# A change to a kernel

A Trainium2 kernel in raw Bass. Each change is traced through the code before it is run; then its result is given, and at the end why.

## The inputs

From the reference program:

~~~python
D_MODEL = 1024
BATCH = 1
SEQ = 256
DEPTH = 2
HEAD_DIM = 64
N_HEADS_A = 4
N_HEADS_B = 4
N_HEADS_C = 4
N_HEADS_D = 4
WA = N_HEADS_A * HEAD_DIM
WB = N_HEADS_B * HEAD_DIM
WC = N_HEADS_C * HEAD_DIM
WD = N_HEADS_D * HEAD_DIM
MIX_WIDTH = WA + WB + WC + WD
DIFF_HALF = HEAD_DIM // 2
Q_BLOCK = 128
MOBA_BLOCK = 256
MOBA_TOPK = 3
DSA_Q_RANK = 128
DSA_KV_RANK = 128
IDX_HEADS = 4
IDX_DIM = 64
DSA_TOPK_MAX = 256
T5_BUCKETS = 32
T5_MAX_DIST = 128
N_BIAS_HEADS = N_HEADS_A + N_HEADS_B + N_HEADS_D
D_FF = 2816
CONV_WIDTH = 3
EPS = 1e-6
NEG = -1e30
SPLIT_SIZES = (WA, WA, WA,
               WB, WB, WB,
               WC, WC, WC, N_HEADS_C, WC,
               DSA_Q_RANK, DSA_KV_RANK, IDX_DIM, IDX_HEADS)
IN_COLS = sum(SPLIT_SIZES)
kernel_name = "hybrid_parallel_heads_diff_moba_fox_dsa_convffn"
_drawn_inputs = setup_inputs
def setup_inputs(seed: int = 0) -> dict:
    key = jax.random.key(seed)
    ks = jax.random.split(key, 20)
    f32 = jnp.float32
    def nrm(k, shape, scale):
        return jax.random.normal(k, shape, f32) * scale
    return {
        "x": nrm(ks[0], (BATCH, SEQ, D_MODEL), 1.0),
        "c": nrm(ks[1], (BATCH, D_MODEL), 1.0),
        "w_ada": nrm(ks[2], (DEPTH, D_MODEL, 6 * D_MODEL), D_MODEL ** -0.5),
        "b_ada": nrm(ks[3], (DEPTH, 6 * D_MODEL), 0.02),
        "norm1_gain": 1.0 + nrm(ks[4], (DEPTH, D_MODEL), 0.02),
        "w_in": nrm(ks[5], (DEPTH, D_MODEL, IN_COLS), D_MODEL ** -0.5),
        "f_bias": 2.0 + nrm(ks[6], (DEPTH, N_HEADS_C), 0.5),
        "diff_lambda": nrm(ks[7], (DEPTH, 4, DIFF_HALF), 0.1),
        "diff_subln_gain": 1.0 + nrm(ks[8], (DEPTH, HEAD_DIM), 0.02),
        "w_dq_up": nrm(ks[9], (DEPTH, DSA_Q_RANK, WD), DSA_Q_RANK ** -0.5),
        "w_didx_q": nrm(ks[10], (DEPTH, DSA_Q_RANK, IDX_HEADS * IDX_DIM), DSA_Q_RANK ** -0.5),
        "w_dkv_up": nrm(ks[11], (DEPTH, DSA_KV_RANK, 2 * WD), DSA_KV_RANK ** -0.5),
        "w_out": nrm(ks[12], (DEPTH, MIX_WIDTH, D_MODEL), MIX_WIDTH ** -0.5),
        "t5_table": nrm(ks[13], (T5_BUCKETS, N_BIAS_HEADS), 0.5),
        "norm2_gain": 1.0 + nrm(ks[14], (DEPTH, D_MODEL), 0.02),
        "w_ffn_up": nrm(ks[15], (DEPTH, D_MODEL, 2 * D_FF), D_MODEL ** -0.5),
        "ffn_conv_w": nrm(ks[16], (DEPTH, CONV_WIDTH, 2 * D_FF), CONV_WIDTH ** -0.5),
        "ffn_conv_b": nrm(ks[17], (DEPTH, 2 * D_FF), 0.02),
        "w_ffn_down": nrm(ks[18], (DEPTH, D_FF, D_MODEL), D_FF ** -0.5),
        "final_gain": 1.0 + nrm(ks[19], (D_MODEL,), 0.02),
    }
def setup_inputs(seed=0):
    import zlib
    import numpy as np
    out = dict(_drawn_inputs(seed))
    spreads = {}
    factors = {'norm1_gain': 4.199,
     'diff_lambda': 3.941,
     'diff_subln_gain': 7.942,
     'norm2_gain': 2.919,
     'ffn_conv_b': 3.515,
     'final_gain': 2.887}
    for name, (base, spread) in spreads.items():
        noise = np.random.default_rng([zlib.crc32(name.encode()), seed]).standard_normal(out[name].shape)
        drawn = base * np.exp(spread * noise) if base else spread * noise
        out[name] = __import__('jax').numpy.asarray(drawn.astype(out[name].dtype))
    for name, factor in factors.items():
        out[name] = (out[name] * factor).astype(out[name].dtype)
    return out
~~~

## The kernel

This version passes the check below. Parts that the changes do not touch are left out, as marked.

~~~python
import math
from contextlib import ExitStack
import concourse.bass as bass
import numpy as np
from concourse import mybir
F32 = mybir.dt.float32
F32R = mybir.dt.float32r
ACT = mybir.ActivationFunctionType
ALU = mybir.AluOpType
AX = mybir.AxisListType
P = 128
EPS = 1e-6
BIG = 1e30
TAKEN = -3e38
D_MODEL, SEQ, DEPTH, D_FF = 1024, 256, 2, 2816
HEAD, HALF, HEADS = 64, 32, 4
GROUP = HEADS * HEAD
KT = D_MODEL // P
TT = SEQ // P
UC = 256
FT = D_FF // P
STEPS = FT // 2
BUCKETS, T5_MAX = 32, 128
TOPK = min(256, SEQ // 4)
REPEAT = 32
C_FC = 9 * GROUP
IN_COLS = C_FC + HEADS + GROUP + 2 * P + HEAD + HEADS
TAIL = IN_COLS - C_FC
T_GC, T_LAT = HEADS, HEADS + GROUP
T_KIDX = T_LAT + 2 * P
T_WIDX = T_KIDX + HEAD
IN_UNITS = [("tail", 512, TAIL - 512), ("tail", 256, 256), ("tail", 0, 256)]
NARROW = TAIL - 512
IN_UNITS += [(what, g, UC) for g in range(3) for what in "qkv"]
NI = len(IN_UNITS)
NO = D_MODEL // UC
PER_LAYER = NI + NO + 3 * STEPS
RAW = 3
MAPS = [(0, h, c) for h in range(4) for c in range(2)] + [(g, h, 0) for g in (1, 3, 2) for h in range(4)]
TURNS = [0, 1, 3, 2]
OUT_K = [k for g in TURNS for k in (2 * g, 2 * g + 1)]
NM = len(MAPS)
NV = 4 * HEADS
def first_map(v):
    return 2 * v if v < HEADS else v + HEADS
def sum_slot(m):
    g, h, comp = MAPS[m]
    return (comp if g == 0 else (m - HEADS) // HEADS % 2, h)
SCALE = [HALF ** -0.5, HEAD ** -0.5, HEAD ** -0.5, HEAD ** -0.5]
# ... lines 50 to 52 left out
VROWS = [64 + 2 * FT, 4 * FT, 2 * FT + KT]
def bucket_rows():
    y = np.arange(384)
    dist = SEQ - 1 - y
    exact = BUCKETS // 2
    d = np.maximum(dist, 0)
    ratio = np.maximum(d, 1).astype(np.float32) / np.float32(exact)
    large = exact + (np.log(ratio) / np.float32(math.log(T5_MAX / exact)) * np.float32(BUCKETS - exact)).astype(np.int32)
    bucket = np.where(d < exact, d, np.minimum(large, BUCKETS - 1))
    rows = np.zeros((BUCKETS + 1, 384), np.float32)
    rows[bucket, y] = dist >= 0
    rows[BUCKETS] = dist < 0
    return rows
NA = 6 * D_MODEL // UC
SETUP_ADA = NA // 3
PAIR_FROM = [SETUP_ADA, NA // 2]
PAIR_TO = NA - 4
GAP_PAIRS = {1: [(0, PAIR_TO), (0, PAIR_TO + 2)], 2: [(1, SETUP_ADA), (1, SETUP_ADA + 2)],
             3: [(1, PAIR_TO), (1, PAIR_TO + 2)]}
GAP_BANKS = {1: (5, 6), 2: (3, 2), 3: (5, 6)}
GAP_BANK = {p: b for n in GAP_PAIRS for p, b in zip(GAP_PAIRS[n], GAP_BANKS[n])}
MLP_STEPS = [(2, 4, 6, 8), ()]
LAG = 2
def mlp_ada(l, j):
    if j not in MLP_STEPS[l]:
        return []
    first = 2 * MLP_STEPS[l].index(j)
    return [("ada", l + 1, u) for u in (first, first + 1)]
def gap_units(n):
    return [("ada", l, u + half) for l, u in GAP_PAIRS.get(n, []) for half in range(2)]
def pair_units(l, u):
    return (u // 2, u // 2 + SETUP_ADA // 2) if l == 0 and u < SETUP_ADA else (u, u + 1)
# ... lines 85 to 104 left out
    at = [0]
    def values(vs):
        for v in vs:
            s.append(("values", v))
            if v % 4 == 3:
                s.append(("heads", v // 4))
            if v == 3:
                s.append(("subln", 0))
            if v == 5:
                s.append(("subln_end", 0))
    def mix():
        if unmixed:
            s.append(("mix", unmixed.pop()))
# ... lines 118 to 130 left out
    def split(i):
        s.extend([("split_hi", i), ("split_lo", i)])
    def choice():
        s.append(choose.pop(0))
    def pair():
        s.append(late[0])
    def pair_turn():
        s.append(("pair_turn",) + late.pop(0)[1:])
# ... lines 139 to 155 left out
    def first_half(i):
        s.append(("unit", i, 0, KT // 2))
    def second_half(i):
        s.extend([("unit", i, KT // 2, KT), ("evac", i)])
# ... lines 160 to 251 left out
def trunk(nc, x, c, w_ada, b_ada, norm1_gain, w_in, f_bias, diff_lambda, diff_subln_gain, w_dq_up,
          w_didx_q, w_dkv_up, w_out, t5_table, norm2_gain, w_ffn_up, ffn_conv_w, ffn_conv_b,
          w_ffn_down, final_gain, buckets, out):
    DIRECT = direct_units()
    DSLOTS = 4
# ... lines 257 to 259 left out
    with ExitStack() as ctx:
        def sb(name, shape, dt=F32):
            return ctx.enter_context(nc.sbuf_tensor(name, shape, dt))
        def sem(name):
            return ctx.enter_context(nc.semaphore(name))
        bank = [ctx.enter_context(nc.psum_tensor(f"bank{i}", [P, 512], F32)) for i in range(8)]
        raw = [sb(f"raw{i}", [P, KT * UC]) for i in range(RAW)]
        w_hi = [sb(f"w_hi{i}", [P, KT * UC], F32R) for i in range(RAW)]
        w_lo = [sb(f"w_lo{i}", [P, KT * UC], F32R) for i in range(RAW)]
        direct = [sb(f"direct{i}", [P, KT * UC]) for i in range(DSLOTS)]
        xT = sb("xT", [P, KT, SEQ])
        act_hi = sb("act_hi", [P, KT, SEQ], F32R)
        act_lo = sb("act_lo", [P, KT, SEQ], F32R)
        mlp_hi = sb("mlp_hi", [P, 2, SEQ], F32R)
        mlp_lo = sb("mlp_lo", [P, 2, SEQ], F32R)
        qkT = sb("qkT", [P, 4, 2, 2, SEQ])
        qiT = sb("qiT", [P, 2, SEQ])
        kiT = sb("kiT", [P, SEQ])
        v_sb = sb("v_sb", [P, 4, TT, GROUP])
# ... lines 279 to 284 left out
        vec = sb("vec", [P, DEPTH, 384])
# ... lines 286 to 290 left out
        mean_w = sb("mean_w", [P, 1])
        ones = sb("ones", [P, P])
        minus_half = sb("minus_half", [P, TT])
        root = sb("root", [P, TT])
        upto = sb("upto", [P, SEQ])
        one = sb("one", [P, 1])
# ... lines 297 to 316 left out
        toeplitz = nc.dram_tensor("toeplitz", (3 * HEADS, REPEAT, 384), F32, kind="Internal").ap()
# ... lines 318 to 326 left out
        conv = work[:, 0:1024].rearrange("p (w f t) -> p w f t", w=2, f=2)
        silu = work[:, 1024:1536].rearrange("p (f t) -> p f t", f=2)
        prod = work[:, 1536:2048].rearrange("p (f t) -> p f t", f=2)
        wide = work[:, 0:KT * SEQ].rearrange("p (k t) -> p k t", k=KT)
# ... lines 331 to 360 left out
        front_hi = sem("front_hi")
        front_lo = sem("front_lo")
        hi_done = sem("hi_done")
        lo_done = sem("lo_done")
        unit_used = sem("unit_used")
        direct_used = sem("direct_used")
        ada_summed = sem("ada_summed")
        ada_scaled = sem("ada_scaled")
        pool_scaled = sem("pool_scaled")
        ada_added = sem("ada_added")
        mod_ready = sem("mod_ready")
        mod_done = sem("mod_done")
        ada_rows = sem("ada_rows")
# ... lines 374 to 379 left out
        ms_inv = sem("ms_inv")
# ... lines 381 to 426 left out
        conv_read = sem("conv_read")
# ... lines 428 to 435 left out
        dve_own = sem("dve_own")
        def unit_no(l, i):
            return PER_LAYER * l + i
        def vector_rows(l, t):
            return 2 * FT if (l, t) == (1, 2) else VROWS[t]
        def wait_raw(eng, n):
            eng.wait_ge(raw_in[n % RAW], 16 * (n // RAW + 1))
        def wait_used(eng, a):
            if DIRECT[a][1:] in sum_no and DIRECT[a][0] == "ada":
                eng.wait_ge(ada_summed, sum_no[DIRECT[a][1:]] + 1)
            else:
                eng.wait_ge(direct_used, product_no[DIRECT[a]] + 1)
        def direct_value(a):
            return 16 * sum(3 if DIRECT[b][0] == "dsa" else 1 for b in range(a % DSLOTS, a + 1, DSLOTS))
        def unit_bank(l, i):
            if (l, i) == (0, 2):
                return bank[2]
            return bank[i % 2 if i < NI else i - NI]
        def pair_bank(l, u):
            if l == 0 and u < SETUP_ADA:
                return bank[(6, 5)[u // 2 % 2]]
            return bank[GAP_BANK.get((l, u), 7)]
        def ada_no(l, u):
            return NA * l + u
        def unit_width(i):
            return IN_UNITS[i][2] if i < NI else UC
        def heads_act(k):
            return (mlp_hi[:, k, :], mlp_lo[:, k, :]) if k < 2 else (act_hi[:, k, :], act_lo[:, k, :])
        def turn_into(n):
            s = slice(2 * TURNS[n], 2 * TURNS[n] + 2)
            return (mlp_hi[:, :, :], mlp_lo[:, :, :]) if n == 0 else (act_hi[:, s, :], act_lo[:, s, :])
        def gated(j):
            return (act_hi[:, 0:2, :], act_lo[:, 0:2, :]) if j == STEPS - 1 else (mlp_hi[:, :, :], mlp_lo[:, :, :])
        def down_part(ct):
            return bank[2][:, 0:SEQ] if ct == KT - 1 else bank[3 + ct // 2][:, (ct % 2) * SEQ:(ct % 2 + 1) * SEQ]
        def out_part_of(ct):
            return bank[4][:, 0:SEQ] if ct == KT - 1 else bank[ct // 2][:, (ct % 2) * SEQ:(ct % 2 + 1) * SEQ]
        def early_tiles(n):
            return 3 if n and n % 2 == 0 else 4
        def adds_before(n):
            return sum(early_tiles(m) - 1 for m in range(n))
        def unit_shape(i):
            return KT * unit_width(i)
# ... lines 479 to 498 left out
        SC = HEADS + NM
# ... lines 500 to 505 left out
        NT = len(turn_order)
# ... lines 507 to 517 left out
        def wait_turned(eng, l, n, slack=0):
            kind, k = freed_by[n]
            if kind == "act":
                eng.wait_ge(pt_act, act_frees * l + k)
            elif kind == "dve":
                eng.wait_ge(pt_dve, dve_frees * l + k)
            else:
                eng.wait_ge(turn_lo, 4 * l + k + 1)
# ... lines 526 to 528 left out
            def rows(t, first, src, n):
                sp.dma_start(rows_in[first:first + n, :, t, :], src.rearrange("l (r n) -> r l n", n=P)).then_inc(
                    rows_sem[min(t, 1)], 16)
# ... lines 532 to 558 left out
            def load_mlp(l, o, what, j):
                n = unit_no(l, NI + NO + o)
                sp.wait_ge(lo_done, n - RAW + 1)
                dst = raw[n % RAW]
                if what == "down":
                    src = w_ffn_down[l, j * UC:(j + 1) * UC, :].rearrange("(f p) n -> p f n", p=P)
                    dst = dst[:, :].rearrange("p (f n) -> p f n", f=2)
                else:
                    c0 = j * UC + (D_FF if what == "value" else 0)
                    src = w_ffn_up[l].rearrange("(k p) n -> p k n", p=P)[:, :, c0:c0 + UC]
                    dst = dst[:, :].rearrange("p (k n) -> p k n", k=KT)
                sp.dma_start(dst, src).then_inc(raw_in[n % RAW], 16)
            def load_bias():
                sp.wait_ge(toep_out, 16)
                for q in range(0, P, REPEAT):
                    sp.dma_start(bias[q:q + REPEAT, :, :],
                                 bass.AP(tensor=toeplitz.tensor, offset=P - 1 - q,
                                         ap=[[384 - 1, REPEAT], [384 * REPEAT, 3 * HEADS], [1, SEQ]])).then_inc(
                        bias_in, 16)
# ... lines 578 to 642 left out
        def _(pool):
# ... lines 644 to 675 left out
            def inverse_root(n):
                pool.wait_ge(ms_inv, n + 1)
                nc.gpsimd.tensor_tensor(root[:, :], root[:, :], minus_half[:, :], ALU.pow).then_inc(rooted, 1)
            def sum_squares(n):
                for k in range(1, early_tiles(n)):
                    pool.wait_ge(squares, KT * n + k + 1)
                    if k > 1:
                        pool.wait_ge(pair_summed, adds_before(n) + k - 1)
                    nc.gpsimd.tensor_tensor(wide[:, 0, :], wide[:, 0, :], wide[:, k, :], ALU.add).then_inc(
                        pair_summed, 1)
            sum_squares(0)
            inverse_root(0)
            for l in range(DEPTH):
# ... lines 689 to 691 left out
                for e in schedules[l]:
# ... lines 693 to 714 left out
                    elif e[0] == "choose" and e[1] == TOPK // 8 - 1:
# ... lines 716 to 718 left out
                        for h in range(HEADS):
                            nc.gpsimd.tensor_tensor(chosen_bias[:, h, 0, :], score[:, 0, :],
                                                    bias[:, 2 * HEADS + h, P:2 * P], ALU.add)
                            nc.gpsimd.tensor_tensor(chosen_bias[:, h, 1:3, :], score[:, 1:3, :],
                                                    bias[:, 2 * HEADS + h, :].rearrange("p (b k) -> p b k", b=2),
                                                    ALU.add).then_inc(own_ready, 1)
                sum_squares(2 * l + 1)
                inverse_root(2 * l + 1)
# ... lines 727 to 732 left out
        def _(pe):
            def product3(dst, lhs, rhs, first, last, check=False):
                (lh, ll), (rh, rl) = lhs, rhs
                pe.matmul(dst, lh, rh, start=first, stop=False, skip_group_check=check)
                pe.matmul(dst, lh, rl, start=False, stop=False, skip_group_check=check)
                return pe.matmul(dst, ll, rh, start=False, stop=last, skip_group_check=check)
            def ada_half(l, u, half, free):
                if free:
                    pe.wait_ge(mod_ready, free)
                a = direct_at[("ada", l, pair_units(l, u)[half])]
                pe.wait_ge(direct_in[a % DSLOTS], direct_value(a))
                w = direct[a % DSLOTS][:, :].rearrange("p (k n) -> p k n", k=KT)
                for i in range(2):
                    for g in range(4):
                        k = 4 * i + g
                        mm = pe.matmul(pair_bank(l, u)[32 * g:32 * g + 32, half * UC:(half + 1) * UC], cond[:, k, :],
                                       w[:, k, :], start=(i == 0), stop=(i == 1))
                mm.then_inc(direct_used, 1)
            def ada(l, u):
                free = max(u - 2, 0) if l == 0 and u < SETUP_ADA else ada_no(l, u)
                for half in range(2):
                    ada_half(l, u, half, free)
            def ada_turn(l, u):
                pe.wait_ge(ada_rows, pair_no[(l, u)] + 1)
                for ct in range(4):
                    mm = pe.transpose(pair_bank(l, u)[:, ct * P:(ct + 1) * P], ada_row[:, ct * P:(ct + 1) * P], ident[:, :])
                mm.then_inc(ada_turned, 2)
            def ada_columns(l, u, n):
                pe.wait_ge(mod_ready, ada_no(l, u))
                pe.wait_ge(ada_summed, sum_no[(l, u)] + n)
                for ct in range(2 * n):
                    c0 = (u % 2) * UC + ct * P
                    mm = pe.matmul(bank[7][:, ct:ct + 1], ada_row[:, c0:c0 + P], ones[:, 0:1], start=True, stop=True)
                mm.then_inc(ada_turned, n)
                turned[0] = ada_no(l, u + n)
            turned = [SETUP_ADA]
            def mean_part(n, tiles):
                for k in tiles:
                    if k == 0:
                        pe.wait_ge(pair_summed, adds_before(n + 1))
                    else:
                        pe.wait_ge(squares, KT * n + k + 1)
                    for t in range(TT):
                        mm = pe.matmul(bank[7][:, t:t + 1], wide[:, k, t * P:(t + 1) * P], mean_w[:, :],
                                       start=(k == early_tiles(n) and t == 0), stop=(k == KT - 1),
                                       skip_group_check=True)
                return mm
            def mean_early(n):
                if n:
                    pe.wait_ge(mod_ready, turned[0])
                mean_part(n, list(range(early_tiles(n), KT - 2)) + [0])
            def mean_late(n):
                mean_part(n, (KT - 2, KT - 1)).then_inc(ms_ready, 1)
            def mean_of(n):
                mean_early(n)
                mean_late(n)
            def spread(n):
                pe.wait_ge(rooted, n + 1)
                for t in range(TT):
                    mm = pe.matmul(rstd[:, t * P:(t + 1) * P], root[:, t:t + 1].to_broadcast([P, P]), ident[:, :],
                                   start=True, stop=True, skip_group_check=True)
                mm.then_inc(rstd_ready, 1)
            def mean_square(n):
                (first, second) = GAP_PAIRS[n]
                free = ada_no(*first)
                mean_early(n)
                ada_half(*first, 0, free)
                mean_late(n)
                ada_half(*first, 1, free)
                spread(n)
                ada_half(*second, 0, free)
                ada_half(*second, 1, free)
            def unit_product(l, i, bk, wait_act=None, k0=0, k1=KT):
                n = unit_no(l, i)
                if n == 2 and k1 <= KT // 2:
                    pe.wait_ge(front_lo, 1)
                else:
                    pe.wait_ge(lo_done, n + 1)
                width = unit_width(i) if i < NI else UC
                wh = w_hi[n % RAW][:, 0:KT * width].rearrange("p (k n) -> p k n", k=KT)
                wl = w_lo[n % RAW][:, 0:KT * width].rearrange("p (k n) -> p k n", k=KT)
                if width < P:
                    for k in range(k0, k1):
                        if wait_act is not None:
                            pe.wait_ge(act_lo_ready, wait_act + k + 1)
                        mm = product3(bk[0:width, 0:SEQ], (wh[:, k, :], wl[:, k, :]), (act_hi[:, k, :], act_lo[:, k, :]),
                                      k == 0, k == KT - 1)
                    return mm
                token_rows = i < NI and IN_UNITS[i][0] in ("tail", "v")
                out = NI <= i < NI + NO
                for at in range(k0, k1):
                    k = OUT_K[at] if out else at
                    hi, lo = heads_act(k) if out else (act_hi[:, k, :], act_lo[:, k, :])
                    for t in range(2):
                        if wait_act is not None and t == 0:
                            pe.wait_ge(act_lo_ready, wait_act + k + 1)
                        s = slice(t * P, (t + 1) * P)
                        if token_rows:
                            mm = product3(bk[:, t * width:(t + 1) * width],
                                          (hi[:, s], lo[:, s]), (wh[:, k, :], wl[:, k, :]),
                                          at == 0 and t == 0, at == KT - 1, True)
                        else:
                            mm = product3(bk[:, t * SEQ:(t + 1) * SEQ], (wh[:, k, s], wl[:, k, s]), (hi, lo),
                                          at == 0 and t == 0, at == KT - 1, True)
                return mm
            def last_out_unit(l):
                n = unit_no(l, NI + NO - 1)
                pe.wait_ge(lo_done, n + 1)
                wh = w_hi[n % RAW][:, :].rearrange("p (k n) -> p k n", k=KT)
                wl = w_lo[n % RAW][:, :].rearrange("p (k n) -> p k n", k=KT)
                for b, c in ((3, 0), (4, 1)):
                    s = slice(c * P, (c + 1) * P)
                    for k in range(KT):
                        mm = product3(bank[b][:, 0:SEQ], (wh[:, k, s], wl[:, k, s]), heads_act(k), k == 0, k == KT - 1)
                    mm.then_inc(unit_used if c else first_half, 1)
            def turn_rows(b, c0, l, t):
                n = vector_rows(l, t)
                return pe.transpose(bank[b][:, c0:c0 + n], rows_in[0:n, l, t, :], ident[0:n, 0:n])
# ... lines 851 to 860 left out
            def first_units(k0, k1):
                for k in range(k0, k1):
                    for i in range(2):
                        unit_product(0, i, bank[i], 0, k, k + 1)
# ... lines 865 to 916 left out
            for l in range(DEPTH):
# ... lines 918 to 920 left out
                for e in schedules[l]:
# ... lines 922 to 1017 left out
                    elif st == "values":
# ... lines 1019 to 1029 left out
                        pe.matmul(o[:, 1, slot, :], pt[:, 1, :], v[:, 0, :], start=True, stop=False)
                        pe.matmul(o[:, 1, slot, :], pt[:, 2, :], v[:, 1, :], start=False, stop=True).then_inc(
                            pv_ready, 1)
                    elif st == "turn":
# ... lines 1034 to 1041 left out
                def up_first():
                    for which, k0, k1 in [(which, k, k + 1) for k in range(KT // 2) for which in range(2)] + [
                            (0, KT // 2, KT), (1, KT // 2, KT)]:
                        mm = unit_product(l, NI + NO + which, bank[which], None if which else KT * (norm + 1), k0, k1)
                        if k1 == KT:
                            mm.then_inc(unit_used, 1)
                def up(j, which):
                    pe.wait_ge(conv_read, 2 * (STEPS * l + j - 1) + which + 1)
                    unit_product(l, NI + NO + 3 * j - 1 + which, bank[which]).then_inc(unit_used, 1)
                def down_product(j):
                    o = 3 * j + 4 if j < STEPS - 1 else 3 * STEPS - 1
                    n = unit_no(l, NI + NO + o)
                    pe.wait_ge(lo_done, n + 1)
                    pe.wait_ge(mlp_lo_ready, STEPS * l + j + 1)
                    wh = w_hi[n % RAW][:, :].rearrange("p (f n) -> p f n", f=2)
                    wl = w_lo[n % RAW][:, :].rearrange("p (f n) -> p f n", f=2)
                    hi, lo = gated(j)
                    for ct in range(KT):
                        if j == 0 and ct == 4:
                            pe.wait_ge(mod_ready, turned[0])
                        for f in range(2):
                            s = slice(ct * P, (ct + 1) * P)
                            mm = product3(down_part(ct), (wh[:, f, s], wl[:, f, s]), (hi[:, f, :], lo[:, f, :]),
                                          j == 0 and f == 0 and ct in (0, 2, 4, 6, 7), j == STEPS - 1 and f == 1, True)
                        if j == STEPS - 1 and ct in (1, 3, 5, 6):
                            mm.then_inc(down_ready, 1)
                    mm.then_inc(unit_used, 1)
                up_first()
                pairs = GAP_PAIRS[norm + 1]
# ... lines 1071 to 1095 left out
        def _(act):
            def split_hi(n, width=UC):
                wait_raw(act, n)
                if n >= RAW:
                    act.wait_ge(unit_used, n - RAW + 1)
                nc.scalar.activation(w_hi[n % RAW][:, 0:KT * width], raw[n % RAW][:, 0:KT * width],
                                     ACT.Copy).then_inc(hi_done, 1)
            def square(n, k):
                act.wait_ge(x_new, KT * n + k + 1)
                nc.scalar.activation(wide[:, k, :], xT[:, k, :], ACT.Square).then_inc(squares, 1)
            def squares_of(n):
                for k in range(KT):
                    square(n, k)
            def take_rows(l, u):
                for unit in pair_units(l, u):
                    wait_used(act, direct_at[("ada", l, unit)])
                act.wait_ge(ada_turned, ada_no(l, u))
                nc.scalar.activation(ada_row[:, :], pair_bank(l, u)[:, :], ACT.Copy).then_inc(ada_rows, 1)
            def ada_scale(l, u):
                a = direct_at[("ada", l, u)]
                w = direct[a % DSLOTS]
                act.wait_ge(direct_in[a % DSLOTS], direct_value(a))
                for k in range(KT):
                    ins = nc.scalar.activation(w[:, k * UC:(k + 1) * UC], w[:, k * UC:(k + 1) * UC], ACT.Identity,
                                               scale=cond[:, k, 0:1])
                ins.then_inc(ada_scaled, 1)
            def modulated(n, l, shift, k0=0, k1=KT):
                for k in range(k0, k1):
                    act.wait_ge(scaled, KT * n + k + 1)
                    nc.scalar.activation(act_hi[:, k, :], wide[:, k, :], ACT.Identity,
                                         bias=mod[:, l, shift + k:shift + k + 1]).then_inc(act_hi_ready, 1)
# ... lines 1127 to 1154 left out
            for l in range(DEPTH):
# ... lines 1156 to 1159 left out
                for e in schedules[l]:
# ... lines 1161 to 1219 left out
                    elif st == "forget_up":
# ... lines 1221 to 1227 left out
                        for h in range(HEADS):
                            ck = bank[4 + h // 2][:, (h % 2) * SEQ:(h % 2 + 1) * SEQ]
                            nc.scalar.activation(own_bias[:, h, 0, :], ck[:, 0:P], ACT.Identity, bias=ncq[:, h:h + 1])
                            nc.scalar.activation(own_bias[:, h, 1:3, :], ck.rearrange("p (b k) -> p b k", b=2),
                                                 ACT.Identity, bias=ncq[:, HEADS + h:HEADS + h + 1]).then_inc(ck_ready, 1)
                    elif st == "softmax":
                        m = NM * l + i
# ... lines 1235 to 1240 left out
                    elif st == "probs":
                        n = turn_no[("probs", i)]
                        if n % 2 == 0:
# ... lines 1244 to 1246 left out
                            nc.scalar.activation(probT[i % 3], bank[4][:, 0:384].rearrange("p (b q) -> p b q", b=3),
                                                 ACT.Copy).then_inc(pt_act, 1)
                    elif st == "turn":
                        n = turn_no[("turn", i, 0)]
                        act.wait_ge(t_ready, NT * l + n + 1)
                        if i:
                            act.wait_ge(unit_used, unit_no(l, NI))
                        nc.scalar.activation(turn_into(i)[0],
                                             bank[4 + n % 2][:, :].rearrange("p (w t) -> p w t", w=2),
                                             ACT.Copy).then_inc(turn_hi, 1)
                    elif st == "resid":
                        square(2 * l + 1, 2 * i)
                        square(2 * l + 1, 2 * i + 1)
                first = unit_no(l, NI + NO)
                modulated(2 * l + 1, l, 3 * KT)
                take_rows(*GAP_PAIRS[2 * l + 1][0])
                def last_tap(j, which):
                    o = which if j == 0 else 3 * j - 1 + which
                    act.wait_ge(unit_used, first + o + 1)
                    if j > 0:
                        act.wait_ge(prod_done, STEPS * l + j)
                    for f in range(2):
                        ch = which * FT + 2 * j + f
                        nc.scalar.activation(conv[:, which, f, :], bank[which][:, f * SEQ:(f + 1) * SEQ], ACT.Identity,
                                             scale=vec[:, l, V_W2 + ch:V_W2 + ch + 1],
                                             bias=vec[:, l, V_CB + ch:V_CB + ch + 1]).then_inc(tap_ready, 1)
                for j in range(STEPS):
                    if j < STEPS - 1:
                        split_hi(first + 3 * j + 2)
                    last_tap(j, 0)
                    if j == 0:
                        take_rows(*GAP_PAIRS[2 * l + 1][1])
                    split_hi(first + (3 * j + 3 if j < STEPS - 1 else 3 * STEPS - 1))
                    last_tap(j, 1)
                    act.wait_ge(conv_read, 2 * (STEPS * l + j) + 1)
                    nc.scalar.activation(silu, conv[:, 0, :, :], ACT.Silu).then_inc(silu_ready, 1)
                    if j < STEPS - 1:
                        split_hi(first + 3 * j + 4)
                    act.wait_ge(prod_done, STEPS * l + j + 1)
                    if 0 < j < STEPS - 1:
                        act.wait_ge(unit_used, first + 3 * j + 2)
                    nc.scalar.activation(gated(j)[0], prod, ACT.Copy).then_inc(mlp_hi_ready, 1)
                    for e in mlp_ada(l, j):
                        if e[1:] in scaled_no:
# ... lines 1291 to 1294 left out
            for k in range(KT):
                square(2 * DEPTH, k)
                if k in (4, 5):
                    nc.scalar.activation(final[:, k, :], xT[:, k, :], ACT.Identity,
                                         scale=vec[:, 0, V_FIN + k:V_FIN + k + 1]).then_inc(fin_act, 1)
            act.wait_ge(rooted, 2 * DEPTH + 1)
            for q in range(2):
                act.wait_ge(finT_ready, 2 * q + 2)
                nc.scalar.activation(x_tok[:, 1, 512 * q:512 * q + 512], bank[2 * q + 1][:, :], ACT.Identity,
                                     scale=root[:, 1:2]).then_inc(out_part[1], 1)
        @block.vector
        def _(dve):
            count = [0]
            def own(ins):
                count[0] += 1
                ins.then_inc(dve_own, 1)
                dve.wait_ge(dve_own, count[0])
            def split_lo(n, width=UC):
                dve.wait_ge(hi_done, n + 1)
                s = slice(0, KT * width)
                nc.vector.tensor_tensor(w_lo[n % RAW][:, s], raw[n % RAW][:, s], w_hi[n % RAW][:, s].bitcast(F32),
                                        ALU.subtract).then_inc(lo_done, 1)
            def take_mean(n):
                dve.wait_ge(ms_ready, n + 1)
                nc.vector.tensor_scalar(root[:, :], bank[7][:, 0:TT], EPS, None, ALU.add).then_inc(ms_inv, 1)
            def modulated(n, l, which, k0=0, k1=KT):
                dve.wait_ge(rstd_ready, n + 1)
                shift = 3 * KT * which
                def low_half(k):
                    dve.wait_ge(act_hi_ready, KT * n + k + 1)
                    nc.vector.scalar_tensor_tensor(act_lo[:, k, :], wide[:, k, :], mod[:, l, shift + k:shift + k + 1],
                                                   act_hi[:, k, :].bitcast(F32), ALU.add, ALU.subtract).then_inc(
                        act_lo_ready, 1)
                for k in range(k0, k1):
                    nc.vector.scalar_tensor_tensor(wide[:, k, :], xT[:, k, :], amp[:, which, k:k + 1], rstd,
                                                   ALU.mult, ALU.mult).then_inc(scaled, 1)
                    if k > k0:
                        low_half(k - 1)
                low_half(k1 - 1)
            def residual(l, gate, kt, src):
                nc.vector.scalar_tensor_tensor(xT[:, kt, :], src, mod[:, l, gate * KT + kt:gate * KT + kt + 1],
                                               xT[:, kt, :], ALU.mult, ALU.add).then_inc(x_new, 1)
            def with_gain(k, done):
                dve.wait_ge(x_new, KT * 2 * DEPTH + k + 1)
                nc.vector.tensor_scalar(final[:, k, :], xT[:, k, :], vec[:, 0, V_FIN + k:V_FIN + k + 1], None,
                                        ALU.mult).then_inc(done, 1)
            def take_mod(l, u):
                n = ada_no(l, u + 2)
                dve.wait_ge(ada_turned, n)
                s = slice(2 * u, 2 * u + 4)
                nc.vector.tensor_reduce(mod[:, l, s], pair_bank(l, u)[:, :].rearrange("p (c g r) -> p c g r", g=4, r=32)[:, :, :, 0],
                                        AX.X, ALU.add).then_inc(mod_ready, 2)
                dve.wait_ge(mod_ready, n)
                nc.vector.tensor_tensor(mod[:, l, s], mod[:, l, s], vec[:, l, V_BADA + 2 * u:V_BADA + 2 * u + 4],
                                        ALU.add).then_inc(mod_done, 1)
            def first_mod(c):
                dve.wait_ge(ada_turned, 2 * c + 2)
                two = lambda v: v.rearrange("p (h k) -> p h k", h=2)[:, :, 2 * c:2 * c + 2]
                nc.vector.tensor_reduce(two(mod[:, 0, 0:2 * KT]),
                                        pair_bank(0, 2 * c)[:, :].rearrange("p (h c g r) -> p h c g r", h=2, g=4, r=32)[:, :, :, :, 0],
                                        AX.X, ALU.add).then_inc(mod_ready, 2)
                dve.wait_ge(mod_ready, 2 * c + 2)
                nc.vector.tensor_tensor(two(mod[:, 0, 0:2 * KT]), two(mod[:, 0, 0:2 * KT]),
                                        two(vec[:, 0, V_BADA:V_BADA + 2 * KT]), ALU.add).then_inc(mod_done, 1)
                wait_mod(2 * c + 2)
                own(nc.vector.scalar_tensor_tensor(amp[:, 0, 2 * c:2 * c + 2], mod[:, 0, KT + 2 * c:KT + 2 * c + 2], 1.0,
                                                   vec[:, 0, V_N1 + 2 * c:V_N1 + 2 * c + 2], ALU.add, ALU.mult))
                modulated(0, 0, 0, 2 * c, 2 * c + 2)
            def take_columns(l, u, n):
                dve.wait_ge(ada_turned, ada_no(l, u + n))
                nc.vector.tensor_tensor(mod[:, l, 2 * u:2 * (u + n)], bank[7][:, 0:2 * n],
                                        vec[:, l, V_BADA + 2 * u:V_BADA + 2 * (u + n)], ALU.add).then_inc(mod_ready, n)
            def wait_mod(n):
                dve.wait_ge(mod_ready, n)
                dve.wait_ge(mod_done, sum(ada_no(*p) < n for p in pair_no))
            def amplitudes(l, which):
                v = V_N2 if which else V_N1
                own(nc.vector.scalar_tensor_tensor(amp[:, which, :], mod[:, l, KT * (3 * which + 1):KT * (3 * which + 2)],
                                                   1.0, vec[:, l, v:v + KT], ALU.add, ALU.mult))
# ... lines 1374 to 1389 left out
            for l in range(DEPTH):
# ... lines 1391 to 1395 left out
                for e in schedules[l]:
# ... lines 1397 to 1498 left out
                    elif st == "mix":
# ... lines 1500 to 1507 left out
                        nc.vector.scalar_tensor_tensor(into[:, 1:3, :], other[:, 1:3, :], ratio[:, 1:2], into[:, 1:3, :],
                                                       ALU.mult, ALU.add).then_inc(mixed, 1)
                    elif st == "heads":
                        own(nc.vector.reciprocal(rinv[:, :, :], rsum[:, i % 2, :, :]))
# ... lines 1512 to 1547 left out
                    elif st == "resid":
# ... lines 1549 to 1551 left out
                        if i == NO - 1:
                            dve.wait_ge(first_half, l + 1)
                            residual(l, 2, 2 * i, out_part_of(2 * i))
                        dve.wait_ge(unit_used, unit_no(l, NI + i) + 1)
                        if i < NO - 1:
                            residual(l, 2, 2 * i, out_part_of(2 * i))
                        residual(l, 2, 2 * i + 1, out_part_of(2 * i + 1))
                first = unit_no(l, NI + NO)
                take_mean(2 * l + 1)
                modulated(2 * l + 1, l, 1)
                def taps(j, which):
                    dve.wait_ge(tap_ready, 4 * (STEPS * l + j) + 2 * which + 2)
                    for tap, lag in ((V_W1, 1), (V_W0, 2)):
                        for f in range(2):
                            ch = which * FT + 2 * j + f
                            dst = conv[:, which, f, lag:SEQ]
                            ins = nc.vector.scalar_tensor_tensor(
                                dst, bank[which][:, f * SEQ:(f + 1) * SEQ - lag], vec[:, l, tap + ch:tap + ch + 1], dst,
                                ALU.mult, ALU.add)
                            if lag == 1:
                                ins.then_inc(dve_own, 1)
                                count[0] += 1
                        if lag == 1:
                            dve.wait_ge(dve_own, count[0])
                    ins.then_inc(conv_read, 1)
                for j in range(STEPS):
                    if j < STEPS - 1:
                        split_lo(first + 3 * j + 2)
                    taps(j, 0)
                    if j < 2:
                        take_mod(*GAP_PAIRS[2 * l + 1][j])
                    for e in mlp_ada(l, j - LAG - 1)[:1]:
                        take_columns(e[1], e[2], 2)
                    split_lo(first + (3 * j + 3 if j < STEPS - 1 else 3 * STEPS - 1))
                    taps(j, 1)
                    dve.wait_ge(silu_ready, STEPS * l + j + 1)
                    dve.wait_ge(conv_read, 2 * (STEPS * l + j) + 2)
                    nc.vector.tensor_tensor(prod, silu, conv[:, 1, :, :], ALU.mult).then_inc(prod_done, 1)
                    if j < STEPS - 1:
                        split_lo(first + 3 * j + 4)
# ... lines 1592 to 1598 left out
                    split_lo(unit_no(l + 1, 0), unit_width(0))
                for k in range(KT):
                    if k < KT - 1:
                        dve.wait_ge(down_ready, 4 * l + (1, 1, 2, 2, 3, 3, 4)[k])
                    else:
                        dve.wait_ge(unit_used, unit_no(l + 1, 0))
                    residual(l, 5, k, down_part(k))
                    if l + 1 == DEPTH and k < 4:
                        with_gain(k, fin_early)
                if l + 1 < DEPTH:
                    split_lo(unit_no(l + 1, 1), unit_width(1))
            for k in (KT - 2, KT - 1):
                with_gain(k, fin_last)
# ... lines 1612 to 1617 left out
def kernel(**inputs):
# ... lines 1619 to 1626 left out
    args = [nc.dram_tensor(n, a.shape, mybir.dt.from_np(a.dtype), kind="ExternalInput").ap() for n, a in arrays.items()]
    args.append(nc.dram_tensor("out_0", (1, SEQ, D_MODEL), F32, kind="ExternalOutput").ap())
# ... lines 1629 to 1632 left out
~~~

## The check

Each version is built for the chip and then run in the instruction-level simulator with its race detector on. The run must end, and the outputs must be finite and agree with the reference within bounds. A version can fail by a data race, a semaphore race, a deadlock, NaN or inf, wrong values, a read of memory that it has not written, or a refusal by the build. The simulator fills memory that was never written with NaN and refuses most reads of bytes that still belong to an earlier tile.

## Change 1, to the kernel above

~~~diff
--- before.py
+++ after.py
@@ -65,6 +65,7 @@
     return rows
 NA = 6 * D_MODEL // UC
 SETUP_ADA = NA // 3
+WIDE_LAYER = DEPTH - 1
 PAIR_FROM = [SETUP_ADA, NA // 2]
 PAIR_TO = NA - 4
 GAP_PAIRS = {1: [(0, PAIR_TO), (0, PAIR_TO + 2)], 2: [(1, SETUP_ADA), (1, SETUP_ADA + 2)],
@@ -268,8 +269,8 @@
         w_lo = [sb(f"w_lo{i}", [P, KT * UC], F32R) for i in range(RAW)]
         direct = [sb(f"direct{i}", [P, KT * UC]) for i in range(DSLOTS)]
         xT = sb("xT", [P, KT, SEQ])
-        act_hi = sb("act_hi", [P, KT, SEQ], F32R)
-        act_lo = sb("act_lo", [P, KT, SEQ], F32R)
+        act = sb("act", [P, KT, 2, SEQ], F32R)
+        act_hi, act_lo = act[:, :, 0, :], act[:, :, 1, :]
         mlp_hi = sb("mlp_hi", [P, 2, SEQ], F32R)
         mlp_lo = sb("mlp_lo", [P, 2, SEQ], F32R)
         qkT = sb("qkT", [P, 4, 2, 2, SEQ])
@@ -364,6 +365,8 @@
         lo_done = sem("lo_done")
         unit_used = sem("unit_used")
         direct_used = sem("direct_used")
+        up_tile = sem("up_tile")
+        up_added = sem("up_added")
         ada_summed = sem("ada_summed")
         ada_scaled = sem("ada_scaled")
         pool_scaled = sem("pool_scaled")
@@ -464,10 +467,22 @@
         def turn_into(n):
             s = slice(2 * TURNS[n], 2 * TURNS[n] + 2)
             return (mlp_hi[:, :, :], mlp_lo[:, :, :]) if n == 0 else (act_hi[:, s, :], act_lo[:, s, :])
+        def wide_up(l, j):
+            return l == WIDE_LAYER and j > 0
+        def tile_no(j, which, f):
+            return 4 * (j - 1) + 2 * which + f
+        def tile_bank(n):
+            return bank[(n + 2) % 3]
+        def up_rows(which, f):
+            return qkT[:, 0, which, f, :]
         def gated(j):
             return (act_hi[:, 0:2, :], act_lo[:, 0:2, :]) if j == STEPS - 1 else (mlp_hi[:, :, :], mlp_lo[:, :, :])
-        def down_part(ct):
-            return bank[2][:, 0:SEQ] if ct == KT - 1 else bank[3 + ct // 2][:, (ct % 2) * SEQ:(ct % 2 + 1) * SEQ]
+        def down_part(l, ct):
+            if ct == KT - 1:
+                return bank[7 if l == WIDE_LAYER else 2][:, 0:SEQ]
+            return bank[3 + ct // 2][:, (ct % 2) * SEQ:(ct % 2 + 1) * SEQ]
+        def mean_bank(n):
+            return bank[4] if n == 2 * DEPTH else bank[7]
         def out_part_of(ct):
             return bank[4][:, 0:SEQ] if ct == KT - 1 else bank[ct // 2][:, (ct % 2) * SEQ:(ct % 2 + 1) * SEQ]
         def early_tiles(n):
@@ -773,7 +788,7 @@
                     else:
                         pe.wait_ge(squares, KT * n + k + 1)
                     for t in range(TT):
-                        mm = pe.matmul(bank[7][:, t:t + 1], wide[:, k, t * P:(t + 1) * P], mean_w[:, :],
+                        mm = pe.matmul(mean_bank(n)[:, t:t + 1], wide[:, k, t * P:(t + 1) * P], mean_w[:, :],
                                        start=(k == early_tiles(n) and t == 0), stop=(k == KT - 1),
                                        skip_group_check=True)
                 return mm
@@ -1045,7 +1060,28 @@
                         mm = unit_product(l, NI + NO + which, bank[which], None if which else KT * (norm + 1), k0, k1)
                         if k1 == KT:
                             mm.then_inc(unit_used, 1)
+                def up_tiles(j, which):
+                    n = unit_no(l, NI + NO + 3 * j - 1 + which)
+                    pe.wait_ge(lo_done, n + 1)
+                    wh = w_hi[n % RAW][:, :].rearrange("p (k n) -> p k n", k=KT)
+                    wl = w_lo[n % RAW][:, :].rearrange("p (k n) -> p k n", k=KT)
+                    for f in range(2):
+                        tile = tile_no(j, which, f)
+                        if tile >= 3:
+                            pe.wait_ge(up_added, tile - 2)
+                        elif tile:
+                            pe.wait_ge(conv_read, 2 * STEPS * l + tile)
+                        both, s = tile_bank(tile), slice(f * P, (f + 1) * P)
+                        for k in range(KT):
+                            pe.matmul(both[:, :], wh[:, k, s], act[:, k, :, :].rearrange("p a t -> p (a t)"),
+                                      start=(k == 0), stop=(k == KT - 1), skip_group_check=True)
+                            mm = pe.matmul(both[:, 0:SEQ], wl[:, k, s], act_hi[:, k, :], start=False,
+                                           stop=(k == KT - 1), skip_group_check=True)
+                        mm.then_inc(unit_used if f else up_tile, 1)
                 def up(j, which):
+                    if wide_up(l, j):
+                        up_tiles(j, which)
+                        return
                     pe.wait_ge(conv_read, 2 * (STEPS * l + j - 1) + which + 1)
                     unit_product(l, NI + NO + 3 * j - 1 + which, bank[which]).then_inc(unit_used, 1)
                 def down_product(j):
@@ -1061,7 +1097,7 @@
                             pe.wait_ge(mod_ready, turned[0])
                         for f in range(2):
                             s = slice(ct * P, (ct + 1) * P)
-                            mm = product3(down_part(ct), (wh[:, f, s], wl[:, f, s]), (hi[:, f, :], lo[:, f, :]),
+                            mm = product3(down_part(l, ct), (wh[:, f, s], wl[:, f, s]), (hi[:, f, :], lo[:, f, :]),
                                           j == 0 and f == 0 and ct in (0, 2, 4, 6, 7), j == STEPS - 1 and f == 1, True)
                         if j == STEPS - 1 and ct in (1, 3, 5, 6):
                             mm.then_inc(down_ready, 1)
@@ -1260,14 +1296,19 @@
                 first = unit_no(l, NI + NO)
                 modulated(2 * l + 1, l, 3 * KT)
                 take_rows(*GAP_PAIRS[2 * l + 1][0])
+                def up_out(j, which, f):
+                    return up_rows(which, f) if wide_up(l, j) else bank[which][:, f * SEQ:(f + 1) * SEQ]
                 def last_tap(j, which):
                     o = which if j == 0 else 3 * j - 1 + which
-                    act.wait_ge(unit_used, first + o + 1)
+                    if not wide_up(l, j):
+                        act.wait_ge(unit_used, first + o + 1)
                     if j > 0:
                         act.wait_ge(prod_done, STEPS * l + j)
                     for f in range(2):
                         ch = which * FT + 2 * j + f
-                        nc.scalar.activation(conv[:, which, f, :], bank[which][:, f * SEQ:(f + 1) * SEQ], ACT.Identity,
+                        if wide_up(l, j):
+                            act.wait_ge(up_added, tile_no(j, which, f) + 1)
+                        nc.scalar.activation(conv[:, which, f, :], up_out(j, which, f), ACT.Identity,
                                              scale=vec[:, l, V_W2 + ch:V_W2 + ch + 1],
                                              bias=vec[:, l, V_CB + ch:V_CB + ch + 1]).then_inc(tap_ready, 1)
                 for j in range(STEPS):
@@ -1316,7 +1357,7 @@
                                         ALU.subtract).then_inc(lo_done, 1)
             def take_mean(n):
                 dve.wait_ge(ms_ready, n + 1)
-                nc.vector.tensor_scalar(root[:, :], bank[7][:, 0:TT], EPS, None, ALU.add).then_inc(ms_inv, 1)
+                nc.vector.tensor_scalar(root[:, :], mean_bank(n)[:, 0:TT], EPS, None, ALU.add).then_inc(ms_inv, 1)
             def modulated(n, l, which, k0=0, k1=KT):
                 dve.wait_ge(rstd_ready, n + 1)
                 shift = 3 * KT * which
@@ -1559,14 +1600,28 @@
                 first = unit_no(l, NI + NO)
                 take_mean(2 * l + 1)
                 modulated(2 * l + 1, l, 1)
+                def up_out(j, which, f):
+                    return up_rows(which, f) if wide_up(l, j) else bank[which][:, f * SEQ:(f + 1) * SEQ]
+                def add_halves(j, which):
+                    for f in range(2):
+                        tile = tile_no(j, which, f)
+                        if f:
+                            dve.wait_ge(unit_used, first + 3 * j + which)
+                        else:
+                            dve.wait_ge(up_tile, 2 * (j - 1) + which + 1)
+                        both = tile_bank(tile)
+                        nc.vector.tensor_tensor(up_rows(which, f), both[:, 0:SEQ], both[:, SEQ:2 * SEQ],
+                                                ALU.add).then_inc(up_added, 1)
                 def taps(j, which):
+                    if wide_up(l, j):
+                        add_halves(j, which)
                     dve.wait_ge(tap_ready, 4 * (STEPS * l + j) + 2 * which + 2)
                     for tap, lag in ((V_W1, 1), (V_W0, 2)):
                         for f in range(2):
                             ch = which * FT + 2 * j + f
                             dst = conv[:, which, f, lag:SEQ]
                             ins = nc.vector.scalar_tensor_tensor(
-                                dst, bank[which][:, f * SEQ:(f + 1) * SEQ - lag], vec[:, l, tap + ch:tap + ch + 1], dst,
+                                dst, up_out(j, which, f)[:, 0:SEQ - lag], vec[:, l, tap + ch:tap + ch + 1], dst,
                                 ALU.mult, ALU.add)
                             if lag == 1:
                                 ins.then_inc(dve_own, 1)
@@ -1602,7 +1657,7 @@
                         dve.wait_ge(down_ready, 4 * l + (1, 1, 2, 2, 3, 3, 4)[k])
                     else:
                         dve.wait_ge(unit_used, unit_no(l + 1, 0))
-                    residual(l, 5, k, down_part(k))
+                    residual(l, 5, k, down_part(l, k))
                     if l + 1 == DEPTH and k < 4:
                         with_gain(k, fin_early)
                 if l + 1 < DEPTH:
~~~

### Trace

1. Diff in order.
- `WIDE_LAYER = 1`.
- `act_hi` and `act_lo` become views of one `act` tensor [P, 8, 2, 256] F32R.
- New semaphores `up_tile` and `up_added`.
- Helpers: `wide_up`, `tile_no`, `tile_bank` (banks 0 to 2), `up_rows` (over `qkT[:, 0]`), `down_part(l, ct)` (bank 7 for ct 7 in layer 1), `mean_bank` (bank 4 for n = 4).
- PE: `mean_part` uses `mean_bank`; `up_tiles` is new; `up` branches to it; `down_product` passes `l`.
- ScalarE: `last_tap` waits on `up_added` and reads `up_rows`.
- VectorE: `take_mean` uses `mean_bank`; `add_halves` is new and runs before `taps`; `taps` reads `up_out`; `residual` takes `down_part(l, k)`.

2. Space and names. `act` takes 8·2·256·4 = 16384 bytes per partition, the same as the two 8192-byte tensors it replaces. The scalar block's parameter is also named `act`, but `act[:, k, :, :]` is used only inside the tensor block, whose parameter is `pe`, so it finds the tensor. The rearrange of `act[:, k, :, :]` to 512 columns is contiguous, since k steps 512 elements. `act_hi[:, s, :]` has stride 512 between tiles, which an access pattern carries.

3. Do the products give the right sum? At k=0 the 512-wide matmul with start covers the whole bank: wh·hi in columns 0:256, wh·lo in 256:512. Then wl·hi with `start=False` adds to 0:256, whose bits are set. No second start falls inside the tile. The sum of both halves equals the old three products. N=512 fills exactly one 2 KiB bank.

4. Are banks reused safely? Tile 0 (j=1, which 0, f 0) goes to bank 2, tile 1 to bank 0, tile 2 to bank 1, tile 3 to bank 2, and the last, tile 39, to bank 41 % 3 = 2.
- Tile 0 has no bank wait of its own, but it follows `lo_done` for its unit, which VectorE gives after the layer's residual reads of bank 2. Layer 1's ct 7 no longer lives there.
- Tile 1 waits `conv_read` ≥ 23, meaning `taps(0, 0)` has read bank 0. Tile 2 waits for 24, meaning bank 1 is read. Those taps themselves follow ScalarE's reads through `tap_ready`.
- Tile 3 waits `up_added` ≥ 1, tile 0's add. Tile 20 waits for 18, which covers tile 17 in the same bank ((17+2)%3 = 1, (20+2)%3 = 1). Tile 39 waits for 37, tile 36.

5. Semaphore values. `up_tile` rises once per (j, which): `add_halves(j, which)` waits `2*(j-1)+which+1`, so 1 for the first and 20 for (10,1). For f=1 the wait is `first + 3*j + which`; unit offset 3j−1+which has then completed, exactly the unit whose last matmul increments. ScalarE waits `tile_no + 1`, so at most 40, and VectorE gives 4·10 = 40. One engine increments each semaphore.

6. Can it lock? At j=5, tile 19 (which 1, f 1) waits for 17, given by `add_halves(5, 0)`, f=0. Before that VectorE does `split_lo(first+17)`, whose `split_hi` waits for offset 14, `up(5, 0)`, already finished. Then `split_lo(first+18)` needs offset 15, `up(5, 1)`, and follows the adds of `taps(5, 0)`. ScalarE's `last_tap(5, 0)` needs adds 17 and 18, which precede VectorE's `tap_ready` wait. Tile 17 waits for 15, given in `taps(4, 1)`, which needs only `up(4, 1)`. No cycle.

7. `up_rows` hazards. Could an add overwrite rows ScalarE still reads? `add_halves(j, 0)` comes after VectorE waited `tap_ready` for (j−1, 0) and (j−1, 1). VectorE's own tap reads of j−1 are closed by its `conv_read` wait before `prod`. The read after the add in `taps` is ordered through `up_added`, ScalarE, and `tap_ready`. For j=1, attention readers of `qkT` finished before the output projection whose completion VectorE waited on.

8. Removed wait: where `wide_up(l, j)` holds, `last_tap` no longer waits `unit_used`. At j=10 ScalarE writes `act_hi[:, 0:2, :]` through `gated`. It has waited `up_added` 40, which VectorE raises only after `unit_used` for the final up unit. The last read of `act` is therefore complete.

9. Bank 7 and bank 4. Layer 1's down ct 7 starts in bank 7 after `mlp_lo_ready`, hence after `take_mean(3)`. GAP 3 pairs use 5 and 6, and `MLP_STEPS[1]` is empty, so no column product enters bank 7. The final mean starts with k = 3 (`early_tiles(4)` is 3), after `squares` 36, which follows the residual of tile 3; bank 4 held ct 2 and 3, both read by then. Where `rstd` lies and the final transposes' banks are left out; no guess is made.

10. Operand legality of the new VectorE add. The line is `nc.vector.tensor_tensor(up_rows(which, f), both[:, 0:SEQ], both[:, SEQ:2 * SEQ], ALU.add)`, with `both = tile_bank(tile)`, a PSUM bank. Both tensor inputs are therefore in PSUM. The Trainium skill's PSUM page says a VectorE instruction may take at most one tensor input from PSUM, and that a second one is read as zeros with no error from the chip. The exceptions there are pointer scalars and the match pairs; `tensor_tensor` is neither. Is one side evacuated first by ScalarE? No line does so: ScalarE reads only `up_rows`, after the add. Other printed VectorE operations pair PSUM with SBUF: `residual` has `src` in PSUM with `xT`, `taps(0, ·)` a bank with `conv`, `take_columns` bank 7 with `vec`. The new line is the first printed of its kind.

11. Effect of that. The operand form is illegal on every schedule, and a build that checks operand spaces refuses it before simulation. If nothing checks and the second input reads zero, wh·lo is lost from every wide up product. That is only a rounding-size term, so the deviation is small and may or may not exceed the bounds. If the simulator reads both, the values are right.

12. Weighing. Ordering, bank reuse, counts and space all close on printed lines. The one fault is certain in form: two PSUM tensor inputs to a VectorE `tensor_tensor`. It is met first at the build. The forecast is a refusal for an operand the hardware rules do not allow, with a silent pass or a small value error as the alternatives if no check exists.

Verdict before the run: the build refuses it (chance of passing: 27 in 100).

### Result

The version was refused by the build.

~~~text
AssertionError: tensor_tensor: in0 and in1 cannot both be in PSUM; an instruction reads at most one non-scalar input from PSUM (copy one to SBUF first)
  line 1346, in trunk: @block.vector
  line 1635, in _: taps(j, 0)
  line 1617, in taps: add_halves(j, which)
  line 1613, in add_halves: nc.vector.tensor_tensor(up_rows(which, f), both[:, 0:SEQ], both[:, SEQ:2 * SEQ],
~~~

## Trying a fix

Step 10 found it: `in0` and `in1` in the message are `both[:, 0:SEQ]` and `both[:, SEQ:2 * SEQ]` of `add_halves`, reached from `taps(j, 0)`. A repair must sum the halves through one PSUM input; no other printed instruction pairs two.

~~~diff
--- before.py
+++ after.py
@@ -1611,6 +1611,6 @@
                             dve.wait_ge(up_tile, 2 * (j - 1) + which + 1)
                         both = tile_bank(tile)
-                        nc.vector.tensor_tensor(up_rows(which, f), both[:, 0:SEQ], both[:, SEQ:2 * SEQ],
-                                                ALU.add).then_inc(up_added, 1)
+                        nc.vector.tensor_reduce(up_rows(which, f), both[:, :].rearrange("p (a t) -> p t a", a=2),
+                                                AX.X, ALU.add).then_inc(up_added, 1)
                 def taps(j, which):
                     if wide_up(l, j):
~~~

`tensor_reduce` takes the whole bank as its one tensor input, seen as 256 columns of two halves, and adds each pair in fp32, so the value is the intended sum. `take_mod` already reduces a bank along `AX.X`. The instruction still gives one `up_added` and adds no intermediate, so every count and order stands. Risks are a refusal of the permuted view and a fault in left-out lines, such as another use of `qkT` or bank 7, that the build error hid. Chance of passing: 79 in 100.

The patched version passed the check.

The run confirms that one strided PSUM view is accepted and that the values stay within bounds; the patched version was not run on a chip. The patch cures the fault: the same two halves are summed through one tensor input, with one instruction and one `up_added` per tile as before. No wait was added, and nothing of the change is given up. The printed code shows no other place to mend.

## Why change 1 failed

The builder allows a VectorE instruction one non-scalar input from PSUM, counted by the memory of the operands and not by bank or schedule. The message states the rule, and the Trainium skill's page on PSUM gives it too. Before the change no such pair arose: `product3` accumulated all three products into the same PSUM columns, and `taps` read one bank beside `conv` in SBUF.

On a chip. The build refuses this version, so no program exists and nothing reaches a chip.

The trace in hindsight. The forecast was right. Step 10 decided it, by naming the memory of both inputs and the rule that allows one from PSUM. The counts recompute: tile 20 waits for 18 and shares bank 1 with tile 17; tile 39 waits for 37; `up_tile` ends at 20 and `up_added` at 40. Step 12 left open whether the builder checks operand memories, and the message settles that it does. The numeric alternatives in step 11 were not run. Steps 7 and 9 rest partly on left-out lines, for the attention readers of `qkT` and for `rstd` and the final transposes. The bank rotation and the 512-column products of steps 3 and 4 stand unchanged in the patched version, which passed.

To carry over. When a change gives a VectorE instruction two tensor inputs, check which memory each of them lies in. If both are PSUM slices, even of one bank, either copy one to SBUF first or, where they are to be summed and one access pattern covers both, read them as a single strided input of a reduction.
